# A change to a kernel

A Trainium2 kernel in Tile. Each change is traced through the code before it is run; then its result is given, and at the end why.

## The inputs

From the reference program:

~~~python
D_MODEL = 1024
BATCH = 1
SEQ = 1024
DEPTH = 2
N_MIXERS = 2
N_A_LAYERS = (DEPTH + 1) // 2
N_B_LAYERS = DEPTH // 2
RMS_EPS = 1e-6
LRU_WIDTH = D_MODEL
LRU_HEADS = 4
LRU_BLOCK = LRU_WIDTH // LRU_HEADS
CONV_WIDTH = 4
LRU_C = 8.0
RWKV_HEAD = 64
RWKV_HEADS = D_MODEL // RWKV_HEAD
DECAY_LORA = 64
AAA_LORA = 64
GATE_LORA = 128
RWKV_GN_EPS = 64e-5
MEM_LEN = 256
MEM_HEADS = 4
MEM_HEAD_DIM = D_MODEL // MEM_HEADS
D_FF = 4 * D_MODEL
kernel_name = "hybrid_rglru_rwkv7_memxattn"
~~~

The reference program's inputs, by name, type and shape:

~~~text
x: float32 [1, 1024, 1024]
mem: float32 [1, 256, 1024]
ln_gains: float32 [2, 6, 1024]
mem_norm: float32 [1024]
a_conv_w: float32 [1, 4, 1024]
a_conv_b: float32 [1, 1024]
a_w_in: float32 [1, 1024, 2048]
a_b_in: float32 [1, 2048]
a_gate_w: float32 [1, 2, 4, 256, 256]
a_gate_b: float32 [1, 2, 4, 256]
a_lambda: float32 [1, 1024]
a_w_out: float32 [1, 1024, 1024]
a_b_out: float32 [1, 1024]
b_mu: float32 [1, 6, 1024]
b_w_rkv: float32 [1, 3, 1024, 1024]
b_w0: float32 [1, 1024]
b_w1: float32 [1, 1024, 64]
b_w2: float32 [1, 64, 1024]
b_a0: float32 [1, 1024]
b_a1: float32 [1, 1024, 64]
b_a2: float32 [1, 64, 1024]
b_g1: float32 [1, 1024, 128]
b_g2: float32 [1, 128, 1024]
b_k_k: float32 [1, 1024]
b_k_a: float32 [1, 1024]
b_r_k: float32 [1, 16, 64]
b_gn_g: float32 [1, 1024]
b_gn_b: float32 [1, 1024]
b_w_o: float32 [1, 1024, 1024]
c_w_q: float32 [2, 1024, 1024]
c_w_kv: float32 [2, 1024, 2048]
c_w_o: float32 [2, 1024, 1024]
m_w_up: float32 [2, 1024, 4096]
m_w_down: float32 [2, 4096, 1024]
~~~

## The kernel

This version passes the check below. Parts that the changes do not touch are left out, as marked.

~~~python
from contextlib import ExitStack
import concourse.bass as bass
import concourse.tile as tile
from concourse import mybir
from concourse.masks import make_identity
F32 = mybir.dt.float32
F32R = mybir.dt.float32r
AF = mybir.ActivationFunctionType
ALU = mybir.AluOpType
AX = mybir.AxisListType
PSUM = bass.MemoryType.PSUM
DRAM = bass.MemoryType.DRAM
BUFS = {"u": 42}
D = 1024
KT = 8
EPS = 1e-6
class Nothing:
    def __getattr__(self, name):
        return self
    def __getitem__(self, key):
        return self
    def __call__(self, *a, **k):
        return self
    def __iter__(self):
        return iter([self, self])
class Net:
    def __init__(self, ctx, tc, I, plan=None):
        self.rec = plan is None
        self.plan = [] if self.rec else plan
        self.taken = self.loaded = self.split_done = 0
        self.raws, self.parts = {}, {}
        self.later, self.between = [], []
        self.depth, self.ahead = 2, 3
        self.I = I
        self.n = 0
        if self.rec:
            self.tc = self.nc = self.ctx = Nothing()
            ctx = tc = Nothing()
        else:
            self.tc, self.nc, self.ctx = tc, tc.nc, ctx
        self.cpool = ctx.enter_context(tc.tile_pool(name="cp", bufs=1))
        self.up = ctx.enter_context(tc.tile_pool(name="up", bufs=1))
        self.zp = ctx.enter_context(tc.tile_pool(name="zp", bufs=1))
        self.sp = ctx.enter_context(tc.tile_pool(name="sp", bufs=24))
        self.pstack = None
        self.psum_layout(4, 0)
        self.dp = ctx.enter_context(tc.tile_pool(name="dp", bufs=1, space=DRAM))
        nc = self.nc
        self.ident = self.const([128, 128], "ident")
        if not self.rec:
            make_identity(nc, self.ident)
        self.nhalf = self.const([128, 16], "nhalf")
        nc.gpsimd.memset(self.nhalf, -0.5)
        self.mem = [self.unit() for _ in range(2)]
        for i, t in enumerate(self.mem):
            nc.sync.dma_start(t, I["mem"][0, i * 128:i * 128 + 128, :])
        self.cols()
        self.cols_fill(nc.scalar, 128)
    def pin(self, ins):
        return self.tc.keep_in_program_order(ins)
    def nm(self, s):
        self.n += 1
        return f"{s}{self.n}"
    def const(self, shape, name):
        return self.cpool.tile(shape, F32, name=name, tag=name)
    def unit(self, dt=F32, tag="u"):
        return self.up.tile([128, 1024], dt, name=self.nm(tag), tag=tag, bufs=BUFS[tag])
    def half_big(self, shape, dt=F32):
        return self.zp.tile([128] + shape, dt, name=self.nm("z"), tag="z", bufs=2)
    def big(self, shape=(8, 512)):
        return [self.half_big(list(shape)) for _ in range(2)]
    def small(self, n=4):
        return self.sp.tile([128, 4], F32, name=self.nm("s"), tag="s")[:, :n]
    def psum_layout(self, two, one):
        if self.rec:
            self.pp = self.pq = Nothing()
            return
        if self.pstack is not None:
            self.pstack.close()
        self.pstack = self.ctx.enter_context(ExitStack())
        pool = lambda n, b: self.pstack.enter_context(self.tc.tile_pool(name=self.nm(n), bufs=b, space=PSUM))
        self.pp = pool("pp", two) if two else None
        self.pq = pool("pq", one) if one else None
    def psum(self):
        return self.pp.tile([128, 1024], F32, name=self.nm("p"), tag="p")
    def bank(self):
        return self.pq.tile([128, 512], F32, name=self.nm("q"), tag="q")
    def dram(self, shape, dt=F32):
        n = self.nm("d")
        return self.dp.tile(shape, dt, name=n, tag=n)
    def cols(self):
        nc, I = self.nc, self.I
        self.col_rows = rows = []
        self.coli = {}
        pos = 0
        self.colt = self.const([128, 328], "colt")
        def add(name, ap, n):
            nonlocal pos
            rows.append((ap.rearrange("a (k p) -> (a k) p", p=128), pos, n * 8))
            self.coli[name] = pos
            pos += n * 8
# ... lines 102 to 117 left out
    def cols_fill(self, queue, upto):
        nc = self.nc
        t = self.unit()
        start = self.col_rows[0][1]
        o = 0
        while self.col_rows and self.col_rows[0][1] + self.col_rows[0][2] <= upto:
            ap, pos, n = self.col_rows.pop(0)
            queue.dma_start(t[o:o + n, 0:128], ap)
            o += n
        p = self.part()
        nc.tensor.transpose(p[:, :o], t[:o, 0:128], self.ident[:o, :o])
        nc.vector.tensor_copy(self.colt[:, start:start + o], p[:, :o])
    def col(self, name, k):
        i = self.coli[name] + k
        return self.colt[:, i:i + 1]
    def colv(self, name, n=8):
        i = self.coli[name]
        return self.colt[:, i:i + n]
    def bcast(self, row):
        t = self.unit()
        self.nc.sync.dma_start(t, row.partition_broadcast(128))
        return t
    def split(self, src, h=None, l=None, view=None):
        h = self.unit(F32R) if h is None else h
        l = self.unit(F32R) if l is None else l
        hv, lv = (h, l) if view is None else (view(h), view(l))
        self.nc.scalar.copy(hv, src)
        self.nc.vector.tensor_sub(lv, src, hv)
        return h, l
    def load(self, desc):
        kind, w = desc[0], desc[1]
        raw = self.unit()
        dma = self.nc.sync.dma_start
        if kind == "f":
            dma(raw.rearrange("p (k f) -> p k f", f=128), w.rearrange("(k p) f -> p k f", p=128))
        elif kind == "k":
            n = 128 // len(w)
            for i, r in enumerate(w):
                dma(raw[i * n:i * n + n], r)
        elif kind == "g":
            for g in range(2):
                dma(raw[:, g * 512:g * 512 + 512].rearrange("p (k j) -> p k j", k=2),
                    w[g].rearrange("(k p) j -> p k j", p=128))
        elif kind == "v":
            dma(raw.rearrange("p (k f) -> p k f", f=256), w.rearrange("(k p) f -> p k f", p=128))
        return raw
    def take(self, desc):
        if self.rec:
            self.plan.append(desc)
            return Nothing(), Nothing()
        i = self.taken
        assert self.plan[i][0] == desc[0], (self.plan[i], desc)
        self.taken += 1
        n = len(self.plan)
        while self.loaded < min(n, i + 1 + self.depth + self.ahead):
            self.raws[self.loaded] = self.load(self.plan[self.loaded])
            self.loaded += 1
            self.advance(i)
        self.advance(i)
        return self.parts.pop(i)
    def advance(self, i):
        while self.split_done < min(self.loaded, i + 1 + self.depth):
            j = self.split_done
            self.parts[j] = self.split(self.raws.pop(j))
            self.split_done += 1
    def part(self):
        return self.bank() if self.pq is not None else self.psum()[:, 0:512]
    def wf(self, w, f):
        return self.take(("f", w[:, f * 128:f * 128 + 128]))
    def wk(self, rows):
        return self.take(("k", rows if isinstance(rows, list) else [rows]))
    def mm3(self, o, a, b, first, last):
        ah, al = a
        bh, bl = b
        mm = self.nc.tensor.matmul
        mm(o, ah, bh, start=first, stop=False)
        mm(o, ah, bl, start=False, stop=False)
        mm(o, al, bh, start=False, stop=last)
    def rstd(self, src, junk, n=D, eps=EPS):
        nc = self.nc
        ss = self.small(1)
        nc.scalar.activation(junk, src, AF.Square, accum_out=ss)
        v = self.small(1)
        nc.gpsimd.tensor_scalar(v, ss, 1.0 / n, eps, ALU.mult, ALU.add)
        r = self.small(1)
        nc.gpsimd.tensor_tensor(r, v, self.nhalf[:, :1], ALU.pow)
        return r
    def prenorm_tile(self, x):
        o = self.unit()
        r = self.rstd(x, o)
        self.nc.vector.tensor_scalar(o, x, r, None, ALU.mult)
        return o
    def half(self, n=512, tiles=None):
        m = 1024 // n
        c = KT // m
        tiles = [self.unit(F32R) for _ in range(2 * c)] if tiles is None else tiles
        h, l = tiles[:c], tiles[c:]
        at = lambda t, k: t[k // m][:, (k % m) * n:(k % m) * n + n]
        return [(at(h, k), at(l, k)) for k in range(KT)]
    def transpose_in(self, xs, g, raw=None, dst=None):
        nc = self.nc
        n = 128 * len(xs)
        dst = self.half(n) if dst is None else dst
        for k in range(KT):
            if k % 2 == 0:
                p = self.psum()
            o = p[:, (k % 2) * 512:(k % 2) * 512 + n]
            for i, x in enumerate(xs):
                nc.tensor.transpose(o[:, i * 128:i * 128 + 128], x[:, k * 128:k * 128 + 128], self.ident)
            gc = self.colt[:, g + k:g + k + 1]
            h, l = dst[k]
            nc.scalar.activation(h, o, AF.Copy, scale=gc)
            if raw is not None:
                nc.scalar.activation(raw(k), o, AF.Copy, scale=gc)
                nc.gpsimd.tensor_tensor(l, raw(k), h, ALU.subtract)
            else:
                nc.vector.scalar_tensor_tensor(l, o, gc, h, ALU.mult, ALU.subtract)
        return dst
    def fphase(self, w, fs, x, evac):
        for i in range(0, len(fs), 2):
            pair = fs[i:i + 2]
            ws = [self.wf(w, f) for f in pair]
            ps = [self.psum() for _ in pair]
            for hf in range(2):
                for (wh, wl), p in zip(ws, ps):
                    for k in range(KT):
                        ks = slice(k * 128, k * 128 + 128)
                        s = slice(hf * 512, hf * 512 + 512)
                        self.mm3(p[:, s], (wh[:, ks], wl[:, ks]), x[hf][k],
                                 k == 0, k == KT - 1)
                        if hf and self.between:
                            self.between.pop(0)()
                self.catch_up()
            for f, p in zip(pair, ps):
                evac(f, p)
    def tile_of(self, z):
        return lambda tt: z[tt // 4][:, :, (tt % 4) * 128:(tt % 4) * 128 + 128]
    def tphase(self, rows, z, post):
        zs = {}
        def zsplit(tt):
            if tt < 8:
                zs[tt] = self.split(z(tt), view=lambda t: t.rearrange("p (k t) -> p k t", t=128))
        zsplit(0)
        ws = [self.wk(r) for r in rows]
        zsplit(1)
        for tt in range(8):
            zsplit(tt + 2)
            zh, zl = zs.pop(tt)
            p = self.psum()
            for k in range(KT):
                ks = slice(k * 128, k * 128 + 128)
                wh, wl = ws[k]
                for n in range(2):
                    s = slice(n * 512, n * 512 + 512)
                    self.mm3(p[:, s], (zh[:, ks], zl[:, ks]), (wh[:, s], wl[:, s]), k == 0, k == KT - 1)
            post(tt, p)
    def catch_up(self):
        while self.later:
            self.later.pop(0)()
    def tail(self, grow, xsrc, xdst, nextg, raw=None, last=False):
        nc = self.nc
        gb = self.bcast(grow)
        st = {"xs": []}
        xt = []
        def turn(xs, hf):
            xt.append(self.transpose_in(xs, nextg, None if raw is None else (lambda k: raw[hf][:, k, :])))
        todo = {}
        def first(tt, src):
            o = self.unit()
            r = self.rstd(src, o)
            x = self.unit()
            nc.sync.dma_start(x, xsrc[tt * 128:tt * 128 + 128, :])
            def second():
                nc.vector.scalar_tensor_tensor(o, src, r, gb, ALU.mult, ALU.mult)
                nc.vector.tensor_add(x, o, x)
                nc.sync.dma_start(xdst[tt * 128:tt * 128 + 128, :], x)
                if last:
                    return
                rn = self.rstd(x, o)
                def third():
                    nc.vector.tensor_scalar(o, x, rn, None, ALU.mult)
                    st["xs"].append(o)
                    if tt % 4 == 3:
                        self.later.append(lambda xs=st["xs"]: turn(xs, tt // 4))
                        st["xs"] = []
                todo[tt, 2] = third
            todo[tt, 1] = second
        def post(tt, src):
            self.catch_up()
            first(tt, src)
            for t, n in ((tt - 1, 1), (tt - 2, 2)) + (((7, 1), (6, 2), (7, 2)) if tt == 7 else ()):
                if (t, n) in todo:
                    todo.pop((t, n))()
        return post, xt
    def head(self, x, g, raw=None, beside=(0, 0)):
        xt = []
        ts = [self.unit() for _ in range(8)]
        for i, t in enumerate(ts):
            self.nc.sync.dma_start(t, x[i * 128:i * 128 + 128, :])
        for hf in range(2):
            xs = [self.prenorm_tile(t) for t in ts[hf * 4:hf * 4 + 4]]
            self.memkv(0, beside[hf])
            xt.append(self.transpose_in(xs, g, None if raw is None else (lambda k: raw[hf][:, k, :])))
        return xt
    def lncol(self, layer, i):
        return self.coli["ln"] + (layer * 6 + i) * 8
    def rglru_cols(self):
        nc = self.nc
# ... lines 326 to 328 left out
        nc.scalar.activation(a, lam, AF.Abs)
        nc.scalar.activation(a, a, AF.Exp, scale=-1.0)
        nc.scalar.activation(b, a, AF.Ln, bias=1.0)
        nc.vector.tensor_scalar(c, lam, -1.0, 0.0, ALU.mult, ALU.max)
# ... lines 333 to 337 left out
        nc.vector.tensor_scalar(self.gbh, self.colv("gate_b", 16), 0.5, None, ALU.mult)
    def rglru(self, xt, post):
        nc, I = self.nc, self.I
        self.rglru_cols()
        w_in = I["a_w_in"][0]
        z = self.big()
        hs = {}
        conv = {}
        def u_head(hd):
            def evac(f, p):
                k = f - 8
                u = self.unit()
                nc.scalar.activation(u, p, AF.Identity, bias=self.col("b_in", f))
                c = self.unit()
                cw = lambda tap: self.col("conv_w", tap * 8 + k)
                nc.vector.tensor_scalar(c, u, cw(3), self.col("conv_b", k), ALU.mult, ALU.add)
                for s in (1, 2, 3):
                    nc.vector.scalar_tensor_tensor(c[:, s:], u[:, :1024 - s], cw(3 - s), c[:, s:], ALU.mult, ALU.add)
                conv[k] = (c, *self.split(c))
            self.fphase(w_in, [8 + 2 * hd, 9 + 2 * hd], xt, evac)
# ... lines 358 to 390 left out
        def y_tiles(fs):
            def evac(f, p):
                y = self.unit()
                nc.scalar.activation(y, p, AF.Gelu_apprx_tanh, bias=self.col("b_in", f))
                ys[f] = y
            self.fphase(w_in, fs, xt, evac)
        def mix(f):
            y, h = ys.pop(f), hs.pop(f)
            for hf in range(2):
                s = slice(hf * 512, hf * 512 + 512)
                nc.vector.tensor_mul(z[hf][:, f, :], y[:, s], h[:, s])
# ... lines 402 to 410 left out
        def post_b(tt, p):
            t = self.unit()
            nc.vector.tensor_add(t, p, bb)
            post(tt, t)
        w = I["a_w_out"][0]
        self.tphase([w[k * 128:k * 128 + 128, :] for k in range(KT)], self.tile_of(z), post_b)
    def memory(self):
        nc, I = self.nc, self.I
        ts = self.mem
        self.mtd = self.dram([4, 128, 1024])
        self.kvd = [self.dram([8, 128, 512]) for _ in range(2)]
        self.kv_done = [0, 0]
        self.kv_store = None
        tiles = [self.unit(F32R) for _ in range(4)]
        self.mt = self.half(256, tiles)
        self.transpose_in([self.prenorm_tile(t) for t in ts], self.coli["mem_norm"], dst=self.mt)
        self.mt_tiles = tiles
    def memory_out(self):
        for i, t in enumerate(self.mt_tiles):
            self.pin(self.nc.sync.dma_start(self.mtd[i], t.bitcast(F32)))
    def memory_again(self):
        tiles = [self.unit(F32R) for _ in range(4)]
        for i, t in enumerate(tiles):
            self.nc.gpsimd.dma_start(t, self.mtd[i])
        self.mt = self.half(256, tiles)
    def memkv(self, layer, n):
        nc, w = self.nc, self.I["c_w_kv"][layer]
        for i in range(self.kv_done[layer], self.kv_done[layer] + n):
            p = self.part()
            for j in range(2):
                if i < 4:
                    f = 2 * i + j
                    wh, wl = self.wf(w, f)
                    for k in range(KT):
                        ks = slice(k * 128, k * 128 + 128)
                        self.mm3(p[:, j * 256:j * 256 + 256], (wh[:, ks], wl[:, ks]), self.mt[k], k == 0, k == KT - 1)
                else:
                    c = 1024 + (i - 4) * 256
                    wh, wl = self.take(("v", w[j * 512:j * 512 + 512, c:c + 256]))
                    for k in range(4):
                        ks = slice(k * 256, k * 256 + 256)
                        h, l = self.mt[j * 4 + k]
                        for m in range(2):
                            ms = slice(m * 128, m * 128 + 128)
                            self.mm3(p[:, m * 256:m * 256 + 256], (h[:, ms], l[:, ms]), (wh[:, ks], wl[:, ks]),
                                     j + k + m == 0, j == 1 and k == 3 and m == 1)
            t = self.unit()
            nc.scalar.copy(t[:, 0:512], p)
            self.kv_flush()
            self.kv_store = self.kvd[layer][i], t
        self.kv_done[layer] += n
    def kv_flush(self):
        if self.kv_store is not None:
            d, t = self.kv_store
            self.pin(self.nc.sync.dma_start(d, t[:, 0:512]))
            self.kv_store = None
    def kv_load(self, layer):
        nc = self.nc
        kt, vt = [], []
        for q in range(2):
            t = self.unit()
            for e in range(2):
                nc.sync.dma_start(t[:, e * 512:e * 512 + 512], self.kvd[layer][2 * q + e])
            kt.append(t)
        for m in range(2):
            t = self.unit()
            nc.sync.dma_start(t.rearrange("p (b c) -> p b c", c=256),
                              self.kvd[layer][4:8, :, m * 256:m * 256 + 256].rearrange("b p c -> p b c"))
            vt.append(t)
        return kt, vt
    def xattn(self, layer, xt, post):
        nc, I = self.nc, self.I
        q = {}
        def evac(f, p):
            q[f] = self.split(p)
        self.memkv(layer, 8 - self.kv_done[layer])
        self.kv_flush()
        kt, vt = self.kv_load(layer)
        self.fphase(I["c_w_q"][layer], list(range(8)), xt, evac)
        kt, vt = [[self.split(t) for t in x] for x in (kt, vt)]
        z = self.big()
        def scores(hd, hf):
            p = self.psum()
            for i in range(4):
                tt = hf * 4 + i
                ts = slice(tt * 128, tt * 128 + 128)
                for j in range(2):
                    f = 2 * hd + j
                    ks = slice((f % 4) * 256, (f % 4) * 256 + 256)
                    qh, ql = q[f]
                    kh, kl = kt[f // 4]
                    self.mm3(p[:, i * 256:i * 256 + 256], (qh[:, ts], ql[:, ts]), (kh[:, ks], kl[:, ks]), j == 0, j == 1)
            mx = self.small(4)
            nc.vector.tensor_reduce(mx, p.rearrange("p (i m) -> p i m", m=256), op=ALU.max, axis=AX.X)
# ... lines 505 to 507 left out
            for i in range(4):
                s = slice(i * 256, i * 256 + 256)
                nc.scalar.activation(e[:, s], p[:, s], AF.Exp, bias=mx[:, i:i + 1], scale=1.0 / 16.0, accum_out=sm[:, i:i + 1])
            nc.vector.reciprocal(sm, sm)
            for i in range(4):
# ... lines 513 to 515 left out
        def flip(e):
            p = self.psum()
            for mt in range(2):
                for i in range(4):
                    nc.tensor.transpose(p[:, mt * 512 + i * 128:mt * 512 + i * 128 + 128],
                                        e[:, i * 256 + mt * 128:i * 256 + mt * 128 + 128], self.ident)
            return self.split(p)
        def values(hd, hf, pt):
            ph, pl = pt
            p = self.psum()
            for j in range(2):
                c = slice(hd * 256 + j * 128, hd * 256 + j * 128 + 128)
                for mt in range(2):
                    s = slice(mt * 512, mt * 512 + 512)
                    vh, vl = vt[mt]
                    self.mm3(p[:, j * 512:j * 512 + 512], (vh[:, c], vl[:, c]), (ph[:, s], pl[:, s]), mt == 0, mt == 1)
            nc.scalar.copy(z[hf][:, 2 * hd:2 * hd + 2, :], p.rearrange("p (j t) -> p j t", t=512))
        steps = [(hd, hf) for hd in range(4) for hf in range(2)]
        es, pts = {}, {}
        for i in range(len(steps) + 2):
            if i < len(steps):
                es[i] = scores(*steps[i])
            if 1 <= i <= len(steps):
                pts[i - 1] = flip(es.pop(i - 1))
            if i >= 2:
                values(*steps[i - 2], pts.pop(i - 2))
        w = I["c_w_o"][layer]
        self.tphase([w[k * 128:k * 128 + 128, :] for k in range(KT)], self.tile_of(z), post)
    def mlp(self, layer, xt, acc, post, late=None):
        nc, I = self.nc, self.I
        up, down = I["m_w_up"][layer], I["m_w_down"][layer]
        NC, G = 16, 2
        def do_up(c):
            out = []
            def evac(f, p):
                r = self.unit()
                nc.scalar.activation(r, p, AF.Relu)
                nc.scalar.activation(r, r, AF.Square)
                out.append(self.split(r))
            self.fphase(up, [2 * c, 2 * c + 1], xt, evac)
            return out
        def do_down(c, r2):
            n = len(r2)
            ws = [self.wk(down[(2 * c + j) * 128:(2 * c + j) * 128 + 128, :]) for j in range(n)]
            for tt in range(8):
                ts = slice(tt * 128, tt * 128 + 128)
                p = self.psum()
                for j in range(n):
                    rh, rl = r2[j]
                    wh, wl = ws[j]
                    for e in range(2):
                        s = slice(e * 512, e * 512 + 512)
                        self.mm3(p[:, s], (rh[:, ts], rl[:, ts]), (wh[:, s], wl[:, s]), j == 0, j == n - 1)
                at = acc[tt // 4][:, tt % 4, :]
                if c == 0:
                    nc.scalar.copy(at, p)
                else:
                    nc.vector.tensor_add(at, at, p)
                if c + n // 2 == NC:
                    post(tt, at)
        ups = [do_up(0)]
        for c in range(NC - G + 1):
            for d in range(c + len(ups), min(c + 2, NC) if c < NC - G else NC):
                ups.append(do_up(d))
            if late is not None and c == NC - G - 5:
                late()
            if c < NC - G:
                do_down(c, ups.pop(0))
            else:
                do_down(c, [r for u in ups for r in u])
SO, ST, ML, ME = (2, 4, 7, 8), (6, 7, 8, 11), (10, 9, 11, 14), (12, 10, 13, 15)
DA = (2, 1)
LD = 6
LC = 0.5 * 0.6065306597126334
def rwkv_consts(self):
    nc = self.nc
    c = self.const
    self.omu = c([128, 48], "omu")
    nc.vector.tensor_scalar(self.omu, self.colv("mu", 48), -1.0, 1.0, ALU.mult, ALU.add)
    self.w0h = c([128, 8], "w0h")
    nc.vector.tensor_scalar(self.w0h, self.colv("w0"), 0.5, None, ALU.mult)
    self.a0h = c([128, 8], "a0h")
    nc.vector.tensor_scalar(self.a0h, self.colv("a0"), 0.5, None, ALU.mult)
    self.kah = c([128, 8], "kah")
    nc.vector.tensor_scalar(self.kah, self.colv("k_a"), 0.5, None, ALU.mult)
    self.kam = c([128, 8], "kam")
    nc.vector.tensor_scalar(self.kam, self.colv("k_a"), -1.0, 1.0, ALU.mult, ALU.add)
    self.ind = c([128, 2], "ind")
    nc.gpsimd.memset(self.ind, 0.0)
    nc.gpsimd.memset(self.ind[0:64, 0:1], 1.0)
    nc.gpsimd.memset(self.ind[64:128, 1:2], 1.0)
    self.id64 = c([128, 64], "id64")
    nc.vector.tensor_add(self.id64, self.ident[:, 0:64], self.ident[:, 64:128])
    self.mask1 = c([128, 128], "mask1")
    nc.gpsimd.memset(self.mask1, 1.0)
# ... lines 611 to 624 left out
def rwkv_make_mix(self, X, i, hf):
    nc = self.nc
    out = []
    for j in range(KT // 2):
        m = self.unit()
        for k in (2 * j, 2 * j + 1):
            o = (k % 2) * 512
            mu = self.col("mu", i * 8 + k)
            nc.scalar.activation(m[:, o:o + 512], X[hf][:, k, :], AF.Copy, scale=self.omu[:, i * 8 + k:i * 8 + k + 1])
            nc.vector.scalar_tensor_tensor(m[:, o + 1:o + 512], X[hf][:, k, :511], mu, m[:, o + 1:o + 512], ALU.mult, ALU.add)
            if hf:
                nc.vector.scalar_tensor_tensor(m[:, o:o + 1], X[0][:, k, 511:512], mu, m[:, o:o + 1], ALU.mult, ALU.add)
        h, l = self.split(m)
        out += [(h[:, s], l[:, s]) for s in (slice(0, 512), slice(512, 1024))]
    return out
def rwkv_lora_weights(self, parts):
    nc = self.nc
    raw = self.unit()
    rv = raw.rearrange("p (k c) -> p k c", c=128)
    now, prev = self.unit(), self.unit()
    o = 0
    for w, mu, n in parts:
        cs = slice(o, o + n)
        nc.sync.dma_start(rv[:, :, cs], w.rearrange("(k p) c -> p k c", p=128))
        i = self.coli["mu"] + mu * 8
        for dst, m in ((now, self.omu[:, mu * 8:mu * 8 + 8]), (prev, self.colt[:, i:i + 8])):
            nc.vector.tensor_tensor(dst.rearrange("p (k c) -> p k c", c=128)[:, :, cs], rv[:, :, cs],
                                    m.unsqueeze(2).broadcast_to([128, 8, n]), ALU.mult)
        o += n
    return [self.split(t) for t in (prev, now)]
def rwkv_early(self):
    rwkv_consts(self)
    I = self.I
    return rwkv_lora_weights(self, [(I["b_w1"][0], 1, 64), (I["b_a1"][0], 4, 64)])
def rwkv(self, X, xt, lw_wa, post):
    nc, I = self.nc, self.I
    mm = nc.tensor.matmul
# ... lines 662 to 674 left out
    raw = self.unit()
# ... lines 676 to 679 left out
    for hf in range(2):
        o = hf * 512
        for lw, sh, hid in maps:
# ... lines 683 to 700 left out
    nc.scalar.activation(h, h, AF.Tanh, scale=0.5)
# ... lines 702 to 709 left out
    def decay(f):
        cs = slice(f * 128, f * 128 + 128)
        c1 = lambda t: t[:, f:f + 1]
# ... lines 713 to 721 left out
        IP = self.unit()
        nc.vector.tensor_tensor_scan(IP, d01, lw, 0.0, ALU.mult, ALU.add)
        P = lw
        nc.scalar.activation(P, IP, AF.Exp)
        nc.scalar.activation(IP, IP, AF.Exp, scale=-1.0)
# ... lines 727 to 729 left out
    def prep(f, pk):
        cs = slice(f * 128, f * 128 + 128)
        c1 = lambda t: t[:, f:f + 1]
        a, P, IP = dk.pop(f)
        kk = self.unit()
        nc.scalar.activation(kk, pk, AF.Copy, scale=self.col("k_k", f))
# ... lines 736 to 741 left out
        at = kk
# ... lines 743 to 750 left out
        st_k[f] = sq, a, at
    def sums(f):
        ps = sm[f] = self.bank()
        for tt in range(8):
            self.between.append(lambda tt=tt: mm(ps[:, tt * 2:tt * 2 + 2], st_k[f][0][:, tt * 128:tt * 128 + 128], self.ind,
                                                 start=True, stop=True))
    def gram(f):
        sq, a, at = st_k.pop(f)
        ps = sm.pop(f)
        d2 = self.sp.tile([128, 16], F32, name=self.nm("d2"), tag="d2", bufs=3)
# ... lines 761 to 799 left out
    def solve_store(q):
        xt_, tmp = sol.pop(q)
        nc.sync.dma_start(Xd[q].rearrange("b q h c s t -> (b q h c) (s t)"), xt_)
        nc.sync.dma_start(Xnd[2 * q:2 * q + 2].rearrange("q h c s t -> (q h c) (s t)"), tmp[0:64])
    def merge_load(q):
        for f in (2 * q, 2 * q + 1):
            XT = self.unit()
            nc.gpsimd.memset(XT, 0.0)
            XN = self.unit()
# ... lines 809 to 816 left out
    def merge(q):
        for f in (2 * q, 2 * q + 1):
            XN, XT = mg.pop(f)
# ... lines 820 to 838 left out
    def aside(step):
        for fn, steps in ((solve_store, ST), (merge, ME), (merge_load, ML), (solve, SO)):
            if step in steps:
                fn(steps.index(step))
    self.depth, self.ahead = DA
# ... lines 844 to 854 left out
    xr.append(rwkv_make_mix(self, X, 0, 1))
    def early(f):
        ld[f] = self.unit()
        nc.sync.dma_start(ld[f], Pd[f * 128:f * 128 + 128, :])
    def evac_r(f, p):
        r = ld.pop(f)
        nc.vector.tensor_mul(r, r, p)
        nc.sync.dma_start(MVd[:, f, 1, :], r)
# ... lines 863 to 876 left out
    raw = self.unit()
    nc.sync.dma_start(raw, hgd)
    hg = self.split(raw, lowr[:, 0, :], lowr[:, 1, :])
    raw = self.unit()
# ... lines 881 to 883 left out
    def evac_v(f, p):
# ... lines 885 to 912 left out
        for src, dst in ((g1, G1d), (vt, G2d)):
            for h in range(2):
                nc.sync.dma_start(dst[(f % 2) * 64:(f % 2) * 64 + 64, (f // 2) * 2 + h, :], src[h * 64:h * 64 + 64, :])
    def early(f):
        cs = slice(f * 128, f * 128 + 128)
        ld[f] = [self.unit() for _ in range(2)]
        nc.sync.dma_start(ld[f][0], MVd[:, f, 1, :])
        for h in range(2):
            nc.sync.dma_start(ld[f][1][hr[h], :], STd[hr[h], f, 1 - h, :])
# ... lines 922 to 924 left out
    def load(n):
        if n >= 8:
            return
        ts = slice(n * 128, n * 128 + 128)
        if n < 2:
            mv = self.half_big([8, 2, 2, 128])
            for h in range(2):
                nc.gpsimd.memset(mv[hr[1 - h], :, h, :, :], 0.0)
            mvb.append(mv)
        mv = mvb[n % 2]
        sts = []
        for g in range(2):
            st = self.unit().rearrange("p (e q w t) -> p e q w t", e=2, q=4, w=2)
            for e in range(2):
                es = slice(n * 128 + e * 64, n * 128 + e * 64 + 64)
                nc.sync.dma_start(st[:, e], STd[:, 4 * g:4 * g + 4, :, es])
            sts.append(st)
        for h in range(2):
            for w in range(2):
                nc.sync.dma_start(mv[hr[h], :, h, w, :], MVd[hr[h], :, w, ts])
        xu = self.unit().rearrange("p (q t) -> p q t", t=128)
        nc.sync.dma_start(xu, XTd[:, :, ts])
        pcs = self.unit().rearrange("p (e q t) -> p e q t", e=2, q=8)
        for e in range(2):
            c, cs = 2 * n + e, slice(e * 64, e * 64 + 64)
            cst[c] = dict(st=[t[:, e] for t in sts], mv=mv[:, :, :, :, cs], xt=xu[:, :, cs],
                          pcs=pcs[:, e], pcc=self.pc[:, c * 8:c * 8 + 8].unsqueeze(2), gts=[])
# ... lines 952 to 954 left out
        ts = slice(n * 128, n * 128 + 128)
# ... lines 956 to 966 left out
    def scan_scale(c):
        if c >= 15:
            return
        s = cst[c]
        s["sc"] = self.unit()
        scv = s["sc"].rearrange("p (q w t) -> p q w t", q=8, w=2)
        for g in range(2):
            qs = slice(4 * g, 4 * g + 4)
            nc.gpsimd.tensor_tensor(scv[:, qs], s["st"][g], s["pcc"][:, qs].unsqueeze(3).broadcast_to([128, 4, 2, 64]), ALU.mult)
# ... lines 976 to 1002 left out
    def post_mean(c):
        s = cst[c]
        sm = lambda: self.sp.tile([128, 8], F32, name=self.nm("g8"), tag="g8", bufs=12)
        s["n"] = mean, var, rs_, nb = sm(), sm(), sm(), sm()
        nc.vector.tensor_reduce(mean, s["y"][:, 0:512].rearrange("p (q i) -> p q i", i=64), op=ALU.add, axis=AX.X)
        nc.gpsimd.tensor_scalar(mean, mean, -1.0 / 64, 0.0, ALU.mult, ALU.add)
    def post_var(c):
        s = cst[c]
        y = s["y"]
        mean, var, rs_, nb = s["n"]
        for q in range(8):
            self.pin(nc.scalar.activation(y[:, 512 + q * 64:576 + q * 64], y[:, q * 64:q * 64 + 64], AF.Square, bias=mean[:, q:q + 1],
                                          accum_out=var[:, q:q + 1]))
        nc.gpsimd.tensor_scalar(var, var, 1.0 / 64, 64e-5, ALU.mult, ALU.add)
        nc.gpsimd.tensor_tensor(rs_, var, self.nhalf[:, :8], ALU.pow)
        nc.gpsimd.tensor_tensor(nb, mean, rs_, ALU.mult)
    def post_norm(c):
        s = cst[c]
        y = s["y"]
        mean, var, rs_, nb = s["n"]
        for q in range(8):
            self.pin(nc.scalar.activation(y[:, q * 64:q * 64 + 64], y[:, q * 64:q * 64 + 64], AF.Identity, bias=nb[:, q:q + 1],
                                          scale=rs_[:, q:q + 1]))
    def flip_out(c):
        s = cst.pop(c)
        y, (g1, g2) = s["y"], s["gs"]
        p = self.part()
        for q in range(4):
            nc.tensor.transpose(p[:, q * 128:q * 128 + 128], y[:, q * 128:q * 128 + 128], self.ident)
        if c % 2 == 0:
            z.append(self.unit().rearrange("p (k t) -> p k t", t=128))
        t = slice((c % 2) * 64, (c % 2) * 64 + 64)
        o = z[-1][:, :, t]
        nc.vector.tensor_mul(o, p.rearrange("p (k t) -> p k t", t=64), g1[:, :, t])
        nc.gpsimd.tensor_add(o, o, g2[:, :, t])
# ... lines 1038 to 1048 left out
    self.depth, self.ahead = 2, 3
# ... lines 1050 to 1052 left out
    for c in range(16):
# ... lines 1054 to 1063 left out
        Y = yp.rearrange("p (q i) -> p q i", i=64)
        for m in range(2):
# ... lines 1066 to 1070 left out
            w_ = y[:, 512 + m * 256:768 + m * 256].rearrange("p (q i) -> p q i", i=64)
            nc.scalar.copy(w_, W[m])
            wsb.append(w_)
            for q, h in heads:
                mm(Y[hr[h], m * 4 + q, :], mv[:, m * 4 + q, h, 1, :], sv[:, m * 4 + q, h, :],
                   start=(m == 0 and q == 0), stop=False)
            if c < 15:
                for h in range(2):
# ... lines 1079 to 1086 left out
        for m in range(2):
            qs = slice(m * 4, m * 4 + 4)
            for q, h in heads:
                mm(U[m][hr[h], q, :], xtc[hr[h], m * 4 + q, :], wsb[m][hr[h], q, :], start=True, stop=True)
            for h in range(2):
                nc.vector.tensor_tensor(sv[hr[h], qs, h, :], U[m][hr[h]], dbv[hr[h], qs].broadcast_to([64, 4, 64]), ALU.mult)
        scan_gram(c + 1, (2,))
        if c < 15:
            for m in range(2):
                qs = slice(m * 4, m * 4 + 4)
                for q, h in heads:
                    mm(S[m][hr[h], q, :], gt_of(m * 4 + q)[:, h, 128:192], sv[:, m * 4 + q, h, :], start=True, stop=True)
                for h in range(2):
                    nc.vector.tensor_add(cst[c + 1]["sv"][hr[h], qs, h, :], pcs[hr[h], qs, :], S[m][hr[h]])
# ... lines 1101 to 1103 left out
        for m in range(2):
            for q, h in heads:
                mm(Y[hr[h], m * 4 + q, :], gt_of(m * 4 + q)[:, h, 64:128], sv[:, m * 4 + q, h, :], start=False,
                   stop=(m == 1 and q == 3))
        nc.scalar.copy(y[:, 0:512], yp)
        s["y"] = y
        post_mean(c)
    post_var(15)
    post_norm(15)
    self.psum_layout(4, 0)
    self.later += [lambda: flip_out(14), lambda: flip_out(15)]
    w = I["b_w_o"][0]
    rows = []
    for q in range(4):
        for h in range(2):
            rows.append([w[(2 * q + pp) * 128 + h * 64:(2 * q + pp) * 128 + h * 64 + 64, :] for pp in range(2)])
    self.tphase(rows, lambda tt: z[tt], post)
def network(net, I, out):
    x = [I["x"][0]] + [net.dram([1024, 1024]) for _ in range(5)] + [out[0]]
    early = []
    g = lambda l, i: I["ln_gains"][l, i]
    net.memory()
    net.memkv(0, 1)
    net.cols_fill(net.nc.gpsimd, 256)
    xt = net.head(x[0], net.lncol(0, 0), beside=(2, 2))
    net.memory_out()
    net.memkv(0, 3)
    net.cols_fill(net.nc.gpsimd, 328)
    post, nxt = net.tail(g(0, 1), x[0], x[1], net.lncol(0, 2))
    net.rglru(xt, post)
    for l in range(2):
        if l == 1:
            xt = nxt
            post, nxt = net.tail(g(1, 1), x[3], x[4], net.lncol(1, 2))
            rwkv(net, raw, xt, early[0], post)
        post, xt = net.tail(g(l, 3), x[3 * l + 1], x[3 * l + 2], net.lncol(l, 4))
        net.xattn(l, nxt, post)
        acc = net.big((4, 1024))
        if l == 0:
            raw = [a.rearrange("p t (k c) -> p (t k) c", c=512) for a in acc]
            post, nxt = net.tail(g(0, 5), x[2], x[3], net.lncol(1, 0), raw=raw)
        else:
            post, nxt = net.tail(g(1, 5), x[5], x[6], None, last=True)
        net.mlp(l, xt, acc, post, (lambda: early.append(rwkv_early(net))) if l == 0 else None)
def kernel(**inputs):
    import numpy as np
    import concourse.bacc as bacc
    from concourse.bass_utils import run_bass_kernel_spmd
    nc = bacc.Bacc("TRN2", target_bir_lowering=False, num_devices=1)
    arrays, I = {}, {}
    for name in inputs:
        a = np.ascontiguousarray(inputs[name])
        arrays["in_" + name] = a
        I[name] = nc.dram_tensor("in_" + name, a.shape, mybir.dt.from_np(a.dtype), kind="ExternalInput").ap()
    out = nc.dram_tensor("out", (1, 1024, 1024), F32, kind="ExternalOutput").ap()
    dry = Net(None, None, I)
    network(dry, I, out)
    with tile.TileContext(nc, schedule_with_timeline_sim=True) as tc:
        with ExitStack() as ctx:
            network(Net(ctx, tc, I, dry.plan), I, out)
    r = run_bass_kernel_spmd(nc, [arrays], core_ids=[0])
    return r.results[0]["out"]
~~~

## The check

Each version is built for the chip and then run in the instruction-level simulator with its race detector on. The run must end, and the outputs must be finite and agree with the reference within bounds. A version can fail by a data race, a semaphore race, a deadlock, NaN or inf, wrong values, a read of memory that it has not written, or a refusal by the build. The simulator fills memory that was never written with NaN and refuses most reads of bytes that still belong to an earlier tile. Tile gives a tile its slot at its first write; tiles of one tag take their slots in the order in which the code first writes them, while other ready work may be reordered; a deadlock over slots is found when the kernel is built.

## Change 1, to the kernel above

~~~diff
--- before.py
+++ after.py
@@ -11,6 +11,8 @@
 PSUM = bass.MemoryType.PSUM
 DRAM = bass.MemoryType.DRAM
 BUFS = {"u": 42}
+GROUPS = [2, 2, 4, 4, 4, 4, 4, 4, 4]
+LATE = 4
 D = 1024
 KT = 8
 EPS = 1e-6
@@ -146,9 +148,17 @@
         return h, l
     def load(self, desc):
         kind, w = desc[0], desc[1]
+        dma = self.nc.sync.dma_start
+        if kind == "w":
+            two = [self.unit() for _ in range(2)]
+            for i, t in enumerate(two):
+                f = (2 * desc[2] + i) * 128
+                dma(t.rearrange("p (k f) -> p k f", f=128), w[:, f:f + 128].rearrange("(k p) f -> p k f", p=128))
+            return two
         raw = self.unit()
-        dma = self.nc.sync.dma_start
-        if kind == "f":
+        if kind == "r":
+            dma(raw, self.spill[w])
+        elif kind == "f":
             dma(raw.rearrange("p (k f) -> p k f", f=128), w.rearrange("(k p) f -> p k f", p=128))
         elif kind == "k":
             n = 128 // len(w)
@@ -178,7 +188,8 @@
     def advance(self, i):
         while self.split_done < min(self.loaded, i + 1 + self.depth):
             j = self.split_done
-            self.parts[j] = self.split(self.raws.pop(j))
+            raw = self.raws.pop(j)
+            self.parts[j] = (raw, self.split(raw[0])) if self.plan[j][0] == "w" else self.split(raw)
             self.split_done += 1
     def part(self):
         return self.bank() if self.pq is not None else self.psum()[:, 0:512]
@@ -233,6 +244,113 @@
             else:
                 nc.vector.scalar_tensor_tensor(l, o, gc, h, ALU.mult, ALU.subtract)
         return dst
+    def combine_in(self, xs, hf, g, B):
+        nc = self.nc
+        raw = B.setdefault("raw", {})
+        for k in range(KT):
+            if k % 2 == 0:
+                t = raw[hf, k // 2] = self.unit()
+            p = self.part()
+            for i, x in enumerate(xs):
+                nc.tensor.transpose(p[:, i * 128:i * 128 + 128], x[:, k * 128:k * 128 + 128], self.ident)
+            nc.scalar.activation(t[:, (k % 2) * 512:(k % 2) * 512 + 512], p, AF.Copy, scale=self.colt[:, g + k:g + k + 1])
+        def parts(name, ts, big=False):
+            if big:
+                z = self.half_big([4, 1024], F32R)
+                st = [z[:, i, :] for i in range(4)]
+            else:
+                st = [self.unit(F32R) for _ in range(4)]
+            for i, t in enumerate(ts):
+                self.split(t, st[i], st[2 + i])
+            at = lambda o, k: st[o + k // 2][:, (k % 2) * 512:(k % 2) * 512 + 512]
+            B[name] = [(at(0, k), at(2, k)) for k in range(4)]
+        r = lambda h, j: [raw[h, 2 * j + i] for i in range(2)]
+        if hf == 0:
+            parts("b11", r(0, 0), True)
+            parts("b21", r(0, 1), True)
+            return
+        b11, b21, b12, b22 = r(0, 0), r(0, 1), r(1, 0), r(1, 1)
+        for i in range(2):
+            nc.vector.tensor_sub(b11[i], b12[i], b11[i])
+            nc.vector.tensor_sub(b12[i], b22[i], b12[i])
+        t1, t3 = b11, b12
+        parts("t1", t1)
+        t2 = [self.unit() for _ in range(2)]
+        for i in range(2):
+            nc.gpsimd.tensor_tensor(t2[i], b22[i], t1[i], ALU.subtract)
+            nc.gpsimd.tensor_tensor(b21[i], b21[i], t2[i], ALU.subtract)
+        parts("t2", t2)
+        parts("t3", t3)
+        parts("b22", b22)
+        parts("t4", b21)
+        del B["raw"]
+    def combine_w(self, two, first):
+        nc = self.nc
+        f0, f1 = two
+        a, b = slice(0, 512), slice(512, 1024)
+        s, t = self.unit(), self.unit()
+        sub = lambda o, x, y: nc.gpsimd.tensor_tensor(o, x, y, ALU.subtract)
+        nc.gpsimd.tensor_tensor(s[:, a], f1[:, a], f1[:, b], ALU.add)
+        sub(s[:, b], s[:, a], f0[:, a])
+        sub(t[:, a], f0[:, a], f1[:, a])
+        sub(t[:, b], f0[:, b], s[:, b])
+        sh, sl = self.split(s)
+        th, tl = self.split(t)
+        u = self.unit(F32R)
+        self.split(f1[:, b], u[:, a], u[:, b])
+        h, l = first
+        return {"a11": (h[:, a], l[:, a]), "a12": (h[:, b], l[:, b]), "a22": (u[:, a], u[:, b]),
+                "s1": (sh[:, a], sl[:, a]), "s2": (sh[:, b], sl[:, b]),
+                "s3": (th[:, a], tl[:, a]), "s4": (th[:, b], tl[:, b])}
+    def product(self, o, a, b, first):
+        h, l = a
+        for k in range(4):
+            ks = slice(k * 128, k * 128 + 128)
+            self.mm3(o, (h[:, ks], l[:, ks]), b[k], first and k == 0, k == 3)
+    def cphase(self, w, n, B, func, evac, ahead=2):
+        nc = self.nc
+        a, b = slice(0, 512), slice(512, 1024)
+        st = {}
+        def begin(i):
+            two, first = self.take(("w", w, i))
+            h, l = first
+            x, z = self.bank(), self.bank()
+            c0, c1 = self.unit(), self.unit()
+            self.product(x, (h[:, a], l[:, a]), B["b11"], True)
+            nc.scalar.copy(c0[:, a], x)
+            self.product(z, (h[:, b], l[:, b]), B["b21"], True)
+            nc.vector.tensor_add(c0[:, a], c0[:, a], z)
+            st[i] = x, c0, c1, two, first
+        sums = {}
+        def finish(i):
+            if i in st and i not in sums:
+                sums[i] = self.combine_w(*st[i][3:])
+        def rest(i):
+            finish(i)
+            A = sums.pop(i)
+            x, c0, c1 = st.pop(i)[:3]
+            y = self.bank()
+            self.product(x, A["s2"], B["t2"], False)
+            nc.scalar.copy(c0[:, b], x)
+            self.product(y, A["s1"], B["t1"], True)
+            nc.scalar.copy(c1[:, b], y)
+            self.product(x, A["s3"], B["t3"], False)
+            nc.vector.tensor_add(c1[:, b], c1[:, b], x)
+            self.product(y, A["s4"], B["b22"], False)
+            nc.vector.tensor_add(c0[:, b], c0[:, b], y)
+            self.product(x, A["a22"], B["t4"], False)
+            nc.scalar.activation(c1[:, a], x, func)
+            nc.scalar.activation(c0, c0, func)
+            nc.scalar.activation(c1[:, b], c1[:, b], func)
+            evac(2 * i, c0)
+            evac(2 * i + 1, c1)
+        for i in range(ahead):
+            begin(i)
+        self.catch_up()
+        for i in range(n):
+            rest(i)
+            if i + ahead < n:
+                begin(i + ahead)
     def fphase(self, w, fs, x, evac):
         for i in range(0, len(fs), 2):
             pair = fs[i:i + 2]
@@ -274,12 +392,14 @@
     def catch_up(self):
         while self.later:
             self.later.pop(0)()
-    def tail(self, grow, xsrc, xdst, nextg, raw=None, last=False):
+    def tail(self, grow, xsrc, xdst, nextg, raw=None, last=False, combine=False):
         nc = self.nc
         gb = self.bcast(grow)
         st = {"xs": []}
-        xt = []
+        xt = {} if combine else []
         def turn(xs, hf):
+            if combine:
+                return self.combine_in(xs, hf, nextg, xt)
             xt.append(self.transpose_in(xs, nextg, None if raw is None else (lambda k: raw[hf][:, k, :])))
         todo = {}
         def first(tt, src):
@@ -483,7 +603,8 @@
         q = {}
         def evac(f, p):
             q[f] = self.split(p)
-        self.memkv(layer, 8 - self.kv_done[layer])
+        if layer == 0:
+            self.memkv(1, 8)
         self.kv_flush()
         kt, vt = self.kv_load(layer)
         self.fphase(I["c_w_q"][layer], list(range(8)), xt, evac)
@@ -541,49 +662,42 @@
                 values(*steps[i - 2], pts.pop(i - 2))
         w = I["c_w_o"][layer]
         self.tphase([w[k * 128:k * 128 + 128, :] for k in range(KT)], self.tile_of(z), post)
-    def mlp(self, layer, xt, acc, post, late=None):
+    def mlp(self, layer, xt, raw, post, late=None):
         nc, I = self.nc, self.I
         up, down = I["m_w_up"][layer], I["m_w_down"][layer]
-        NC, G = 16, 2
-        def do_up(c):
-            out = []
-            def evac(f, p):
-                r = self.unit()
-                nc.scalar.activation(r, p, AF.Relu)
-                nc.scalar.activation(r, r, AF.Square)
-                out.append(self.split(r))
-            self.fphase(up, [2 * c, 2 * c + 1], xt, evac)
-            return out
-        def do_down(c, r2):
-            n = len(r2)
-            ws = [self.wk(down[(2 * c + j) * 128:(2 * c + j) * 128 + 128, :]) for j in range(n)]
+        self.spill = [self.dram([128, 1024]) for _ in range(32)]
+        def out(f, c):
+            nc.scalar.activation(c, c, AF.Square)
+            nc.sync.dma_start(self.spill[f], c)
+        self.psum_layout(0, 8)
+        self.depth, self.ahead = 1, 1
+        self.cphase(up, 16, xt, AF.Relu, out)
+        self.psum_layout(4, 0)
+        self.depth, self.ahead = 2, 3
+        acc = self.big((4, 1024))
+        raw += [t.rearrange("p t (k c) -> p (t k) c", c=512) for t in acc]
+        f = 0
+        for g in GROUPS:
+            last = f + g == 32
+            ws = [(self.take(("r", f + j)), self.wk(down[(f + j) * 128:(f + j) * 128 + 128, :])) for j in range(g)]
+            if late is not None and f == LATE * 4:
+                late()
             for tt in range(8):
                 ts = slice(tt * 128, tt * 128 + 128)
                 p = self.psum()
-                for j in range(n):
-                    rh, rl = r2[j]
-                    wh, wl = ws[j]
+                for j, ((rh, rl), (wh, wl)) in enumerate(ws):
                     for e in range(2):
                         s = slice(e * 512, e * 512 + 512)
-                        self.mm3(p[:, s], (rh[:, ts], rl[:, ts]), (wh[:, s], wl[:, s]), j == 0, j == n - 1)
+                        self.mm3(p[:, s], (rh[:, ts], rl[:, ts]), (wh[:, s], wl[:, s]), j == 0, j == g - 1)
                 at = acc[tt // 4][:, tt % 4, :]
-                if c == 0:
+                if f == 0:
                     nc.scalar.copy(at, p)
                 else:
                     nc.vector.tensor_add(at, at, p)
-                if c + n // 2 == NC:
+                if last:
                     post(tt, at)
-        ups = [do_up(0)]
-        for c in range(NC - G + 1):
-            for d in range(c + len(ups), min(c + 2, NC) if c < NC - G else NC):
-                ups.append(do_up(d))
-            if late is not None and c == NC - G - 5:
-                late()
-            if c < NC - G:
-                do_down(c, ups.pop(0))
-            else:
-                do_down(c, [r for u in ups for r in u])
-SO, ST, ML, ME = (2, 4, 7, 8), (6, 7, 8, 11), (10, 9, 11, 14), (12, 10, 13, 15)
+            f += g
+SO, ST, ML, ME = (4, 6, 7, 9), (5, 9, 8, 13), (10, 9, 11, 14), (12, 10, 13, 15)
 DA = (2, 1)
 LD = 6
 LC = 0.5 * 0.6065306597126334
@@ -1136,15 +1250,14 @@
             xt = nxt
             post, nxt = net.tail(g(1, 1), x[3], x[4], net.lncol(1, 2))
             rwkv(net, raw, xt, early[0], post)
-        post, xt = net.tail(g(l, 3), x[3 * l + 1], x[3 * l + 2], net.lncol(l, 4))
+        post, xt = net.tail(g(l, 3), x[3 * l + 1], x[3 * l + 2], net.lncol(l, 4), combine=True)
         net.xattn(l, nxt, post)
-        acc = net.big((4, 1024))
+        raw = []
         if l == 0:
-            raw = [a.rearrange("p t (k c) -> p (t k) c", c=512) for a in acc]
             post, nxt = net.tail(g(0, 5), x[2], x[3], net.lncol(1, 0), raw=raw)
         else:
             post, nxt = net.tail(g(1, 5), x[5], x[6], None, last=True)
-        net.mlp(l, xt, acc, post, (lambda: early.append(rwkv_early(net))) if l == 0 else None)
+        net.mlp(l, xt, raw, post, (lambda: early.append(rwkv_early(net))) if l == 0 else None)
 def kernel(**inputs):
     import numpy as np
     import concourse.bacc as bacc
~~~

### Trace

1. The hunks in order.
 - Constants `GROUPS` (sum 32) and `LATE`.
 - `load`: kind "w" fills two "u" tiles, and kind "r" reads `self.spill[w]`.
 - `advance`: for "w", `parts` keeps both raws plus one split pair.
 - New `combine_in`, `combine_w`, `product`, `cphase`, using tags "u" (42 slots), "z" (2 slots) and PSUM tags "p"/"q".
 - `tail(combine=)`: `turn` goes to `combine_in`.
 - `xattn`: `memkv(1, 8)` at layer 0.
 - `mlp`: DRAM `spill` of 32 tiles, layouts (0,8) then (4,0), and accumulators taken later.
 - Step tuples `SO`, `ST`.
 - `network`: `raw = []`, `combine=True`.

2. Is the seven-product arithmetic right? Let f0 hold A11|A12 and f1 hold A21|A22. `combine_w` gives s1=A21+A22, s2=s1-A11, s3=A11-A21, s4=A12-s2. `combine_in` gives t1=B12-B11, t3=B22-B12 (read before overwriting), t2=B22-t1, t4=B21-t2.
 In `rest`, x = P1+s2·t2 goes to c0[b] and y = s1·t1 goes to c1[b]. Then x += s3·t3 and c1[b] += x gives C22. Next y += s4·B22 and c0[b] += y gives C12. Finally x += A22·(B21-t2) gives C21. C11 = P1+P2 is in c0[a]. The algebra closes.

3. Is resuming x with `start=False` after a read legal? Each bank() is a whole 512-column bank of its own. The PSUM page of the Trainium skill says a matmul without the first flag adds where the bit is set, that the last flag has no effect, and that a synchronised mid-group read is allowed. `product(x, ..., True)` set the bits over all columns, and no other group shares the bank. Nothing is lost there.

4. Are spill reads ahead of their writes? "r" 0 is the second descriptor after w14. `begin(14)` follows `rest(12)`, and with depth 1, ahead 1, `take` then loads r0. `spill[0]` was written in `rest(0)`. All other "r" loads come after `rest(15)`. In layer 1 `self.spill` is replaced before any of its reads. Written first in every case.

5. `raw = []` goes to `tail`; `raw += [...]` extends that same list before any post, so `raw[hf]` exists when the lambda runs. The "z" slots: xattn's z halves are last read by `zsplit(7)`, issued at tt=5, and `half_big` in `combine_in` follows in post(6). The accumulators follow `begin(15)`, the last use of b11 and b21. "z" closes.

6. New steps: q0 solve 4, store 5, load 10, merge 12; q1 6, 9, 9, 10; q2 7, 8, 11, 13; q3 9, 13, 14, 15. `aside` runs store before load within step 9. The order holds. Whether hidden lines also call `memkv(1, ...)` is not visible, so nothing is concluded from it.

7. Do the "u" slots suffice in cphase proper? t1, t2, t3, b22, t4 take 4 each, 20. With c0, f0, f1 for two items (6), the next split item (4), one raw pair (2) and at most 7 for `combine_w`, the sum is 39, plus c1 is 40, and the next tail's gb makes 41. It fits in 42.

8. Do they suffice earlier, in xattn's `tphase` with the combining tail? There depth is 2 and ahead is 3. After the eighth `wk` take, `while self.loaded < min(n, i + 1 + self.depth + self.ahead)` has loaded five further descriptors, all "w": w0..w4. That is 10 raw tiles. `advance` split two of them, 4 more tiles, and since `(raw, self.split(raw[0]))` keeps the raws, the total is 14. The old "f" kind would hold 2·2+3 = 7. These 14 are read only in `cphase`, after `psum_layout(0, 8)`, or split there.

9. Now the posts. Held throughout: gb 1, ws 16, w 14, total 31. In program order zsplit(6) would make 43, but matmul 4 can be moved ahead and frees zs4, so that point is passable. Work may be reordered, so only what truly waits on later slots counts.
 At o5 and x5: zs6 is freeable by matmul 6, zs7 holds 2, o0..o4 5, x4 1, o5 1, x5 1: 31+11 = 42 less nothing else, or by count 31+2+5+1+2 = 41.

10. Correction to the first total in step 9: the sum is 41, not 42. After x5 is placed, second(4) and third(4) run and x4 goes. Live: 31 + zs7 (2) + o0..o5 (6) + x5 (1) = 40.

11. post(6) begins with `catch_up`, which runs turn(xs, 0), that is `combine_in` for hf 0. It takes `t = raw[hf, k // 2] = self.unit()` four times: t0, t1 fill slots 41 and 42. t2 finds no free slot. Which of the 42 can end without t2?
 - o0..o3: read by `nc.tensor.transpose` for k=7. `part()` is `psum()[:, 0:512]`, a "p" tile of four. p6 was written before the turn and is read by first(6), whose o6 comes after t2 and t3. k=4, 5, 6 fill the other three slots, and their evacuations need t2 or t3. k=7 has no PSUM slot, so o0..o3 stay.
 - zs7 and ws: matmul 7 writes p7, which follows the turn's eight "p" tiles in tag order. They stay.
 - x5: third(5) needs rn from second(5). Its `small` tiles come after first(6)'s ss, which is first written by the activation into o6. It stays.
 - o4, o5: wait for turn 1. gb: read by second(7). The w tiles: need cphase.

12. Is the count sound against the older form? There the turn needs 8 tiles from `half`: 1+16+7+2+6+1 = 33, plus 8 is 41, without the four `mt` tiles that the older kernel still holds for layer 1's `memkv`. With "w" ahead it is 40+4 = 44. With `mt` left aside, the difference is the 7 extra prefetched tiles less the 4 fewer of the turn.

13. Could an unplaced w tile relieve it? The loads are written in `take` calls before zsplit(1), and tag order gives them slots before the posts' tiles. No. Any surviving mem tile would only add to the 44.

14. Weighing: arithmetic, PSUM bits, DRAM order and "z" reuse hold. In layer 0's first combining tail, t2 waits for a "u" slot while every holder waits for t2 or something behind it, on any schedule that keeps tag order. The forecast is a slot deadlock, expected when the build schedules the kernel, before any run.

Verdict before the run: it deadlocks (chance of passing: 10 in 100).

### Result

The version deadlocked.

~~~text
DeadlockException: Deadlock detected!
Tile u785_5157 (needed by I-5163, InstActivation from kernel.py::256) is waiting for a slot of tag 'u' of pool 'up' (bufs=42); all of that tag's slots are held by u479_2992, u597_3933, u598_3934, u600_3939, u601_3940, u685_4601, u686_4602, u688_4607, u689_4608, u691_4613, u692_4614, u693_4617, u694_4618, u695_4621, u696_4622, u697_4625, u698_4626, u699_4629, u700_4630, u701_4633, u702_4634, u703_4637, u704_4638, u705_4641, u706_4642, u707_4645, u708_4646, u709_4649, u710_4650, u711_4653, u712_4654, u718_4714, u726_4776, u737_4847, u748_4919, u759_4991, u767_5010, u768_5011, u770_5063, u774_507 [cut]
Tile p790_5177 (needed by I-5178, InstMatmult from kernel.py::255) is waiting for a slot of tag 'p' of pool 'pp1' (bufs=4); all of that tag's slots are held by p778_5082, p786_5158, p787_5164, p789_5171.
If the tiles on a line above must be live at the same time, raise bufs= for their tag or give some of them another tag.
  line 1274, in kernel: with tile.TileContext(nc, schedule_with_timeline_sim=True) as tc:
~~~

## Why change 1 failed

Another version passed the same check. Against the failing version (the hunks that bear on the fault; 4 others are left out):

~~~diff
--- before.py
+++ after.py
@@ -13,6 +13,7 @@
 BUFS = {"u": 42}
 GROUPS = [2, 2, 4, 4, 4, 4, 4, 4, 4]
 LATE = 4
+UP = (2, 2)
 D = 1024
 KT = 8
 EPS = 1e-6
@@ -178,15 +179,16 @@
         i = self.taken
         assert self.plan[i][0] == desc[0], (self.plan[i], desc)
         self.taken += 1
-        n = len(self.plan)
-        while self.loaded < min(n, i + 1 + self.depth + self.ahead):
+        while self.within(i, self.loaded, self.depth + self.ahead):
             self.raws[self.loaded] = self.load(self.plan[self.loaded])
             self.loaded += 1
             self.advance(i)
         self.advance(i)
         return self.parts.pop(i)
+    def within(self, i, j, room):
+        return j < len(self.plan) and sum(1 + (e[0] == "w") for e in self.plan[i + 1:j + 1]) <= room
     def advance(self, i):
-        while self.split_done < min(self.loaded, i + 1 + self.depth):
+        while self.split_done < self.loaded and self.within(i, self.split_done, self.depth):
             j = self.split_done
             raw = self.raws.pop(j)
             self.parts[j] = (raw, self.split(raw[0])) if self.plan[j][0] == "w" else self.split(raw)
@@ -670,7 +672,7 @@
             nc.scalar.activation(c, c, AF.Square)
             nc.sync.dma_start(self.spill[f], c)
         self.psum_layout(0, 8)
-        self.depth, self.ahead = 1, 1
+        self.depth, self.ahead = UP
         self.cphase(up, 16, xt, AF.Relu, out)
         self.psum_layout(4, 0)
         self.depth, self.ahead = 2, 3
~~~

`take` counts descriptors, but a "w" descriptor costs more slots: `load` fills two "u" tiles, and `advance` stores `(raw, self.split(raw[0]))`, so the raws stay. After the eighth `wk` take in layer 0's `tphase`, depth 2 and ahead 3 leave five "w" descriptors loaded, two of them split: 10 + 4 = 14 tiles, read out only in `cphase`.

The names fit the turn inside post(6): `u785` is `combine_in`'s third raw tile, p786, p787 and p789 are k=4, 5, 6, and p790 is k=7. Held: gb 1, weights 16, w 14, the last z split 2, o0 to o5 6, x5 1, first two raw tiles 2, together 42 (two names fall in the cut). k=4 to 6 cannot be evacuated without the tiles that wait, k=7 finds no "p" slot, and o0 to o3 stay until k=7. Everything else waits behind the turn.

The rule, tag-ordered slots at first write, is the checker's stated one.

`within` weighs a "w" as 2: room 5 admits two loaded, room 2 one split, 6 tiles, so the turn's count is 36 where it was 44. That cures it. `UP = (2, 2)` restates the old one-and-one in the new units for "w" descriptors; once only "r" and "k" remain ahead, it admits four of them where the old window admitted two.

On a chip. The build stops while the instructions are being ordered, so no program exists and nothing reaches a chip.

The trace in hindsight. No deciding step fails; step 9's first total, 42, is a slip that step 10 corrects to 41. Steps 8 to 11 decided it: 14 prefetched tiles, 40 live before the turn, t0 and t1 in the last two slots, t2 stuck. The message agrees: `u785` waits at the third raw tile, x4 is gone from the holders, and the "p" slots are held by p778 (the matmul of tt=6) and k=4 to 6. Step 12's difference, 41 + 7 - 4 = 44, recounts correctly with `mt` left aside.

Step 6 left hidden lines alone. Step 3 closed the resumed bank on chip rules; four hunks of the repair are not printed, and this run does not show whether the flags as written here would have been accepted. Step 7's count in `cphase` was not reached here either. No second fault was named.

To carry over. When a prefetch queue gains a descriptor kind that fills more tiles or keeps its raws, recount the window in tiles at the previous phase's tail, where that phase's weights and the next phase's first buffers are live together.
